# A change to a kernel

A Trainium2 kernel in raw Bass. Each change is traced through the code before it is run; then its result is given, and at the end why.

## The inputs

From the reference program:

~~~python
D_MODEL = 1024
BATCH = 1
SEQ = 512
DEPTH = 1
HEAD_DIM = 64
SB_HEADS = 8
SA_HEADS = 8
SA_KV_HEADS = 2
IDX_HEADS = 8
IDX_DIM = 32
TOPK_MAX = 256
Q_BLOCK = 128
D_FF = 4 * D_MODEL
EPS = 1e-6
SB_W = SB_HEADS * HEAD_DIM
SA_QW = SA_HEADS * HEAD_DIM
SA_KVW = SA_KV_HEADS * HEAD_DIM
IDX_QW = IDX_HEADS * IDX_DIM
SPLIT_SIZES = (SB_W, SB_W, SB_W, SA_QW, SA_KVW, SA_KVW, IDX_QW, IDX_DIM, IDX_HEADS, D_MODEL, D_MODEL)
PROJ_W = SB_W * 3 + SA_QW + 2 * SA_KVW + IDX_QW + IDX_DIM + IDX_HEADS + 2 * D_MODEL
kernel_name = "hybrid_stickbreak_dsa_gated_block"
_drawn_inputs = setup_inputs
def setup_inputs(seed: int = 0) -> dict:
    key = jax.random.key(seed)
    ks = jax.random.split(key, 16)
    L = DEPTH
    def nrm(k, shape, fan_in):
        return jax.random.normal(k, shape, jnp.float32) * (fan_in ** -0.5)
    def gain(k, shape):
        return 1.0 + 0.02 * jax.random.normal(k, shape, jnp.float32)
    return {
        "x": jax.random.normal(ks[0], (BATCH, SEQ, D_MODEL), jnp.float32),
        "norm_mix": gain(ks[1], (L, D_MODEL)),
        "w_in": nrm(ks[2], (L, D_MODEL, PROJ_W), D_MODEL),
        "q_norm_sb": gain(ks[3], (L, HEAD_DIM)),
        "k_norm_sb": gain(ks[4], (L, HEAD_DIM)),
        "q_norm_sa": gain(ks[5], (L, HEAD_DIM)),
        "k_norm_sa": gain(ks[6], (L, HEAD_DIM)),
        "w_branch_sb": nrm(ks[7], (L, SB_W, D_MODEL), SB_W),
        "w_branch_sa": nrm(ks[8], (L, SA_QW, D_MODEL), SA_QW),
        "w_out": nrm(ks[9], (L, D_MODEL, D_MODEL), D_MODEL),
        "norm_mlp": gain(ks[10], (L, D_MODEL)),
        "w_ff1": nrm(ks[11], (L, D_MODEL, D_FF), D_MODEL),
        "w_ff2": nrm(ks[12], (L, D_FF, D_MODEL), D_FF),
    }
def setup_inputs(seed=0):
    import zlib
    import numpy as np
    out = dict(_drawn_inputs(seed))
    spreads = {}
    factors = {'q_norm_sb': 8.0, 'k_norm_sb': 8.0, 'q_norm_sa': 8.0, 'k_norm_sa': 8.0, 'norm_mlp': 3.367}
    for name, (base, spread) in spreads.items():
        noise = np.random.default_rng([zlib.crc32(name.encode()), seed]).standard_normal(out[name].shape)
        drawn = base * np.exp(spread * noise) if base else spread * noise
        out[name] = __import__('jax').numpy.asarray(drawn.astype(out[name].dtype))
    for name, factor in factors.items():
        out[name] = (out[name] * factor).astype(out[name].dtype)
    return out
~~~

## The kernel

This version passes the check below. Parts that the changes do not touch are left out, as marked.

~~~python
from contextlib import ExitStack
import concourse.bass as bass
from concourse import mybir
ALU = mybir.AluOpType
ACT = mybir.ActivationFunctionType
AX = mybir.AxisListType
F32 = mybir.dt.float32
F32R = mybir.dt.float32r
I32 = mybir.dt.int32
BF16 = mybir.dt.bfloat16
P = 128
S = 512
D = 1024
FF = 4 * D
TB = S // P
KD = D // P
# ... lines 17 to 25 left out
C_QSB, C_KSB, C_VSB, C_QSA, C_KVI = 0, 512, 1024, 1536, 2048
C_KW = 2560
C_GATE = 2600
RAW, CUT, SLAB = 4, 2, 2048
GROUPS = [C_KVI, C_QSB, C_KSB, C_QSA, C_VSB]
KVI, QSB, KSB, QSA, VSB = range(5)
SL_PROJ = 0
SL_GATE = SL_PROJ + 2 * len(GROUPS)
SL_BR = SL_GATE + 8
SL_OUT = SL_BR + 4
SL_FF = SL_OUT + 4
FG = 8
A11, S2, A12, S1, S4, S3, A22 = range(7)
HI = [A11, A12, S1, S2, S3, S4, A22]
LAST_BANK = [0, 1, 4, 5, 6, 7, 2, 3, 0]
# ... lines 41 to 47 stand in the diff
    with ctx:
        def sb(name, shape, dt, where=ctx):
            return where.enter_context(nc.sbuf_tensor(name, shape, dt))
        def sem(name):
            return ctx.enter_context(nc.semaphore(name))
        early = ExitStack()
        kv_sb = sb("kv_sb", [P, 2, 4, S], F32, early)
        kT_sb, v_sb = kv_sb[:, 0], kv_sb[:, 1]
# ... lines 56 to 63 left out
        b_hi = sb("b_hi", [P, KD, S], F32R, late)
        b_lo = sb("b_lo", [P, KD, S], F32R, late)
        cut3_hi = sb("cut3_hi", [P, SLAB], F32R, late)
        cut3_lo = sb("cut3_lo", [P, SLAB], F32R, late)
        late.close()
        sb("under_attention_and_mlp", [P, 24, S], F32)
        cut_hi = sb("cut_hi", [P, CUT, SLAB], F32R)
        cut_lo = sb("cut_lo", [P, CUT, SLAB], F32R)
        a_hi = sb("a_hi", [P, KD, S], F32R)
        a_lo = sb("a_lo", [P, KD, S], F32R)
        raw = sb("raw", [P, RAW, SLAB], F32)
# ... lines 75 to 96 left out
        ident_b, mask_b = const_b[:, 0, :], const_b[:, 1, :]
        cold_b = sb("cold_b", [P, S], BF16)
# ... lines 99 to 115 left out
        x_tok = gates[:, 0:8, :].rearrange("p (m a) b -> p m (a b)", m=TB)
        xres = x_tok
# ... lines 118 to 126 left out
        raw_f, raw_w = [raw[:, (SL_FF + j) % RAW, :] for j in (0, 1)], [raw[:, (SL_FF + j) % RAW, :] for j in (2, 3)]
# ... lines 128 to 136 left out
        home4 = [(pair(cut_hi[:, s, a:a + 1024]), pair(cut_lo[:, s, a:a + 1024])) for s in range(2) for a in (0, 1024)]
# ... lines 138 to 146 left out
        kw_raw = lg[:, 0, 0:320].rearrange("p (k c) -> p k c", k=KD)
# ... lines 148 to 151 left out
        kw_both = sp_hi[:, 0:104 * KD].rearrange("p (k c) -> p k c", k=KD)
        kw_hi, kw_gap, kw_lo = kw_both[:, :, 0:40], kw_both[:, :, 40:64], kw_both[:, :, 64:104]
# ... lines 154 to 162 left out
        ps = ctx.enter_context(nc.psum_tensor("ps", [P, 8 * S], F32))
        def bank(j, a=0, b=S):
            return ps[:, j * S + a:j * S + b]
        x_in = [sem(f"x_in{j}") for j in range(TB)]
        x2_in = [sem(f"x2_in{j}") for j in range(TB)]
        mix_row_in = sem("mix_row_in")
        one_row_made = sem("one_row_made")
        mix_spread = sem("mix_spread")
        mlp_gain_in = sem("mlp_gain_in")
        gains_in = sem("gains_in")
        half_in = [sem(f"half_in{j}") for j in range(2)]
        half_hi = sem("half_hi")
        half_cut = sem("half_cut")
        kw_in = sem("kw_in")
        raw_in = [sem(f"raw_in{j}") for j in range(RAW)]
        hi_done = sem("hi_done")
        lo_done = sem("lo_done")
        half_done = sem("half_done")
        pool_self = sem("pool_self")
        dve_self = sem("dve_self")
        act_self = sem("act_self")
        ident_done = sem("ident_done")
        const_made = sem("const_made")
        const_cut = sem("const_cut")
# ... lines 187 to 194 left out
        row_scaled = sem("row_scaled")
        nt_done = sem("nt_done")
        nt_hi = sem("nt_hi")
        nt_cut = sem("nt_cut")
        proj_done = sem("proj_done")
        sq_done = sem("sq_done")
        ss_done = sem("ss_done")
        hr_done = sem("hr_done")
        proj_out = sem("proj_out")
        tr_done = sem("tr_done")
# ... lines 205 to 210 stand in the diff
        ix_ready = sem("ix_ready")
        wT_done = sem("wT_done")
        w_ready = sem("w_ready")
        rel_done = sem("rel_done")
        relu_done = sem("relu_done")
        score_done = sem("score_done")
        causal_done = sem("causal_done")
# ... lines 218 to 269 left out
        def rows(w, r0, nk, c0, nc_):
            return w[r0:r0 + nk * P, c0:c0 + nc_].rearrange("(k p) c -> p k c", p=P)
        x_d = x[0]
        win, wsb, wsa, wout, wf1, wf2 = w_in[0], w_branch_sb[0], w_branch_sa[0], w_out[0], w_ff1[0], w_ff2[0]
        def slab_source(i):
            if i < SL_GATE:
                g, half = divmod(i - SL_PROJ, 2)
                return [(0, P, 4, rows(win, half * 512, 4, GROUPS[g], 512))]
            if i < SL_BR:
                return [(0, P, 8, rows(win, 0, 8, C_GATE + 256 * (i - SL_GATE), 256))]
            if i < SL_OUT:
                q = i - SL_BR
                c0 = 512 * (q // 2)
                if q % 2 == 0:
                    return [(0, P, 4, rows(wsb, 0, 4, c0, 512))]
# ... lines 285 to 287 left out
            return [(0, P, 4, rows(wout, half * 512, 4, n * 512, 512))]
        def slab_arrived(i):
            n = sum(len(slab_source(j)) for j in range(i % RAW, i + 1, RAW))
            return raw_in[i % RAW], 16 * n
        def slab_used(i):
            if i < SL_GATE:
                g, half = divmod(i - SL_PROJ, 2)
                return (proj_done, 4 * g + 4) if half or g == 0 else (half_done, g)
            if i < SL_BR:
                return gate_done, 2 * (i - SL_GATE) + 2
            if i < SL_OUT:
                return br_done, 4 * (i - SL_BR) + 4
            n, half = divmod(i - SL_OUT, 2)
            return (wo_done, 4 * n + 4) if half or n == 1 else (half_done, len(GROUPS))
        def ff_arrived(j, g):
            return raw_in[(SL_FF + j) % RAW], 16 * g + slab_arrived(SL_FF - RAW + j)[1] + 16
        def ff_slab(n, half):
            if isinstance(n, int) and n == 0 and half == 0:
                return cut3_hi[:, :], cut3_lo[:, :]
            return cut_hi[:, half, :], cut_lo[:, half, :]
        def prod_end(g, q):
            return 14 * g + 2 * q + 2
        def cut_slot(i, part, k, nk):
            w = SLAB // nk
            return part[:, i % CUT, k * w:(k + 1) * w]
        def act_cut(i, part=0, parts=1):
            if part == 0:
                nc.scalar.wait_ge(*slab_arrived(i))
                if i >= CUT:
                    nc.scalar.wait_ge(*slab_used(i - CUT))
            w = SLAB // parts
            cut = nc.scalar.activation(cut_slot(i, cut_hi, part, parts), raw[:, i % RAW, part * w:(part + 1) * w], ACT.Copy)
            if part == parts - 1:
                cut.then_inc(hi_done, 1)
        def dve_cut(i, part=0, parts=1):
            nc.vector.wait_ge(hi_done, i + 1)
            w = SLAB // parts
            cut = nc.vector.tensor_tensor(cut_slot(i, cut_lo, part, parts), raw[:, i % RAW, part * w:(part + 1) * w],
                                          cut_slot(i, cut_hi, part, parts).bitcast(F32), ALU.subtract)
            if part == parts - 1:
                cut.then_inc(lo_done, 1)
        def stationary_weights(i, k, nk, col, dst, rhs_hi, rhs_lo, start, stop):
            w_hi = cut_slot(i, cut_hi, k, nk)[:, col:col + P]
            w_lo = cut_slot(i, cut_lo, k, nk)[:, col:col + P]
# ... lines 332 to 334 left out
        def moving_weights(i, k, dst, l_hi, l_lo, start, stop):
            w_hi, w_lo = cut_slot(i, cut_hi, k, 4), cut_slot(i, cut_lo, k, 4)
# ... lines 337 to 343 left out
        def sa_head(n):
            r, g = divmod(n % 8, SAKV)
            return GQ * g + r
        block = ctx.enter_context(nc.Block())
        @block.sync
        def _(sp):
            def load(i):
# ... lines 351 to 357 stand in the diff
            sp.dma_start(x_tok[:, 0, :], x_d[0:P, :]).then_inc(x_in[0], 16)
            def load_half(i, hf):
# ... lines 360 to 367 stand in the diff
            for m in range(2, TB):
                sp.dma_start(x_tok[:, m, :], x_d[m * P:(m + 1) * P, :]).then_inc(x_in[m], 16)
            for j, g in enumerate((q_norm_sb, k_norm_sb, q_norm_sa, k_norm_sa)):
                sp.dma_start(gain_rows[j:j + 1, :].rearrange("o (a b) -> o a b", b=HD),
                             g.unsqueeze(1).to_broadcast([1, 2, HD])).then_inc(gains_in, 16)
            sp.dma_start(kw_raw, rows(win, 0, 8, C_KW, 40)).then_inc(kw_in, 16)
            for i in range(2, 6):
                load(i)
            sp.wait_ge(kix_out, 1)
            for quad in range(4):
                p = slice(IXD * quad, IXD * quad + IXD)
                sp.dma_start(k_in[p, :], k_parts[quad % 2][0:IXD, :].bitcast(F32)).then_inc(ix_stacked, 16)
            sp.wait_ge(tr_out, 4)
            for quad in range(4):
                p = slice(IXD * quad, IXD * quad + IXD)
                for h in range(4):
                    sp.dma_start(q_in[p, h::4, :],
# ... lines 385 to 387 left out
            for m in range(TB):
                sp.wait_ge(mg_cut, 4 * (m // 2) + 4)
                if m == 2:
                    sp.dma_start(mlp_gain, norm_mlp.to_broadcast([P, D])).then_inc(mlp_gain_in, 16)
                sp.dma_start(xres[:, m, :], x_d[m * P:(m + 1) * P, :]).then_inc(x2_in[m], 16)
            def load_f(n, half):
                j = (SL_FF + half) % RAW
                sp.dma_start(raw[:, j, :].rearrange("p (k c) -> p k c", k=8),
                             wf1[:, bass.ds(512 * n + 256 * half, 256)].rearrange("(k p) c -> p k c", p=P)
                             ).then_inc(raw_in[j], 16)
            def load_w(n, half):
                j = (SL_FF + 2 + half) % RAW
                sp.dma_start(raw[:, j, :].rearrange("p (j c) -> p j c", j=2),
                             wf2[bass.ds(512 * n, 512), :].rearrange("(j h p) c -> h p j c", h=2, p=P)[half]
                             ).then_inc(raw_in[j], 16)
            for half in range(2):
                sp.wait_ge(lo_done, SL_FF - RAW + half + 1)
                load_f(0, half)
            for half in range(2):
                sp.wait_ge(lo_done, SL_FF - 2 + half + 1)
                load_w(0, half)
            sp.wait_ge(f_lo, 1)
            load_f(1, 0)
            sp.wait_ge(f_lo, 2)
            load_f(1, 1)
            def load_round(g, f0=True, rest=True):
                if f0:
                    sp.wait_ge(f_lo, 2 * g + 3)
                    load_f(g + 2, 0)
                if rest:
                    sp.wait_ge(r_lo, 7 * g + 1)
                    load_w(g + 1, 0)
                    if f0:
                        sp.wait_ge(f_lo, 2 * g + 4)
                        load_f(g + 2, 1)
                    sp.wait_ge(r_lo, 7 * g + 5)
                    load_w(g + 1, 1)
            load_round(0)
            with sp.Fori(1, FG - 2) as g:
                load_round(g)
            load_round(FG - 2, f0=False)
            for v, (m, c0, c1) in enumerate(OUT_PARTS):
                sp.wait_ge(x_final, v + 1)
                sp.dma_start(out[0, m * P:(m + 1) * P, c0:c1], xres[:, m, c0:c1]).then_inc(y_out, 16)
            sp.wait_ge(y_out, 16 * len(OUT_PARTS))
        @block.gpsimd
        def _(pool):
            count = [0]
            def link(ins):
                count[0] += 1
                ins.then_inc(pool_self, 1)
                pool.wait_ge(pool_self, count[0])
            pool.memset(minus_half[:, :], -0.5)
            pool.memset(one_row, 1.0).then_inc(one_row_made, 1)
            link(pool.memset(ident[:, :], 0.0))
# ... lines 443 to 446 left out
            link(pool.memset(const_f[:, 2, :], 0.0))
            pool.affine_select(out=const_f[:, 0, :], in_=const_f[:, 0, :], compare_op=ALU.is_ge, fill=0.0, base=0,
                               pattern=[[-1, P]], channel_multiplier=1)
            pool.affine_select(out=const_f[:, 2, :], in_=const_f[:, 2, :], compare_op=ALU.is_gt, fill=MASKED, base=0,
                               pattern=[[1, P]], channel_multiplier=-1).then_inc(const_made, 1)
            def rows_rsqrt(m):
                pool.wait_ge(row_sq, m + 1)
                link(pool.tensor_scalar(row_ms[:, m:m + 1], row_ss[:, m:m + 1], 1.0 / D, EPS, ALU.mult, ALU.add))
                pool.tensor_tensor(row_r[:, m:m + 1], row_ms[:, m:m + 1], minus_half[:, 0:1],
# ... lines 456 to 463 stand in the diff
            n_norm = 0
            for g in range(4):
                nh = 2 if g == KVI else 8
                for m in range(TB):
                    if g == KSB and m != 2:
                        b = (1, 2, None, 3)[m]
                        pool.wait_ge(score_done, 8 * b)
# ... lines 471 to 475 left out
                    link(pool.tensor_scalar(head_ms[:, j, 0:nh], head_ss[:, j, 0:nh], 1.0 / HD, EPS, ALU.mult, ALU.add))
# ... lines 477 to 479 left out
                if g == QSB:
                    link(pool.iota(dist_i, pattern=[[-1, S]], base=S - P, channel_multiplier=1))
                    pool.tensor_copy(dist[:, :], dist_i).then_inc(dist_done, 1)
                    link(pool.memset(topmask[0], 0.0))
# ... lines 484 to 487 left out
            for n in range(32):
# ... lines 489 to 492 left out
                if n % 8 == 0:
                    if b:
                        pool.wait_ge(mask_ready, b)
                    link(pool.tensor_scalar(bias, dist[:, (3 - b) * P:S], -0.5, None, ALU.mult))
# ... lines 497 to 506 left out
            def left_low(g, q):
                pool.wait_ge(l_hi, 7 * g + HI.index(q) + 1)
                return pool.tensor_tensor(left_lo[:, q], left[q], left_hi[:, q].bitcast(F32), ALU.subtract).then_inc(l_lo, 1)
            def left_parts(g, first=False):
# ... lines 511 to 517 left out
                pool.tensor_tensor(sum_of[S2], sum_of[S1], h11, ALU.subtract).then_inc(s_made, 1)
                left_low(g, S2)
                pool.tensor_tensor(sum_of[S3], h11, h21, ALU.subtract).then_inc(s_made, 1)
                pool.wait_ge(s_made, 4 * g + 2)
                pool.tensor_tensor(sum_of[S4], h12, sum_of[S2], ALU.subtract).then_inc(s_made, 1)
# ... lines 523 to 527 left out
            for c in range(4):
                pool.wait_ge(hid_hi, c + 1)
                pool.tensor_tensor(left_lo[:, c], pair(hid[:, c, :]), left_hi[:, c].bitcast(F32), ALU.subtract).then_inc(hid_lo, 1)
        @block.scalar
        def _(act):
            A = nc.scalar.activation
            def norm_square(m, src, junk):
                A(junk, src, ACT.Square, accum_out=row_ss[:, m:m + 1]).then_inc(row_sq, 1)
            def norm_hi(u, dst):
                m, hf = divmod(u % 8, 2)
# ... lines 538 to 546 stand in the diff
                act.wait_ge(x_in[m], 16)
                if m >= 1:
# ... lines 549 to 557 stand in the diff
                    act_half(1)
                    act.wait_ge(raw_in[1], 16)
                    act_cut(1, 1, 2)
                else:
                    norm_hi(2 * m - 2, a_hi)
                    norm_hi(2 * m - 1, a_hi)
            norm_hi(6, a_hi)
            norm_hi(7, a_hi)
            act.wait_ge(gain_t, 1)
            A(gain[:, :], bank(7, 0, 4), ACT.Copy).then_inc(gain_ready, 1)
            act.wait_ge(gain_ready, 1)
            for j in (0, 2):
                A(gain[:, j:j + 1], gain[:, j:j + 1], ACT.Copy, scale=HD ** -0.5).then_inc(gain_ready, 1)
            act.wait_ge(kw_in, 16)
            A(kw_hi, kw_raw, ACT.Copy).then_inc(kw_hi_done, 1)
            def square(n):
# ... lines 574 to 577 left out
                w = P if g == KVI else S
                A(slot(2)[:, 0:w], bank(m, 0, w), ACT.Square).then_inc(sq_done, 1)
            def turned(n):
# ... lines 581 to 583 left out
                if g == KVI:
                    A(k_sa[:, t], bank(b, 0, P), ACT.Copy, scale=gain[:, 3:4])
                    A(q_parts[0][:, :, t], bank(b, P, 3 * P).rearrange("p (a b) -> p a b", a=2),
                      ACT.Copy).then_inc(qix_hi, 1)
                else:
                    dst, gj = {QSB: (q_sb, 0), KSB: (kT_sb, 1), QSA: (qT_sa, 2)}[g]
                    A(dst[:, :, t], bank(b).rearrange("p (a b) -> p a b", a=4), ACT.Copy,
                      scale=gain[:, gj:gj + 1]).then_inc(tr_out, 1)
            def index_start():
                act.wait_ge(wT_done, 1)
                A(w_tok[:, :, :], bank(7, 0, TB * IXH).rearrange("p (a b) -> p a b", a=TB), ACT.Copy,
                  scale=IXH ** -0.5).then_inc(w_ready, 1)
                act.wait_ge(ix_stacked, 20 * 16)
                A(q_stack[:, 0:4, :], q_in[:, 0:4, :], ACT.Copy).then_inc(ix_ready, 1)
            def index_relus(part, cut=None):
                for u in range(4 * part, 4 * part + 4):
# ... lines 600 to 603 left out
                    A(rel[u % 2][:, 0:w], bank(6 + u % 2, 0, w), ACT.Relu, scale=IXD ** -0.5).then_inc(relu_done, 1)
                    if cut is not None:
                        act_cut(cut, u % 4, 4)
            for g in range(5):
                if g == KVI:
                    for m in range(3):
                        square(m)
                else:
                    if g == QSB:
                        act.wait_ge(gain_ready, 3)
                    for m in range(TB):
# ... lines 615 to 621 stand in the diff
                        if g == KSB:
                            index_relus(2 + m, 2 * g + 2 if m == 1 else None)
                        square(4 * g + m)
                if g == KVI:
                    act.wait_ge(kix_done, 1)
                    A(kw_low[0:40, :], bank(6)[64:104, :], ACT.Copy).then_inc(kix_low, 1)
                if g == QSB:
                    index_start()
                if g < VSB:
                    act_cut(2 * g + 3)
            def zset(h):
                return ps[:, 3 * (h % 2) * S:3 * (h % 2) * S + ZW]
            def decay(h):
# ... lines 635 to 638 left out
                A(buf, zset(h), ACT.Abs).then_inc(act_self, 1)
                act.wait_ge(act_self, 2 * h + 1)
                A(buf, buf, ACT.Exp, scale=-1.0).then_inc(act_self, 1)
            def log_of_decay(h):
                buf = lg[:, h % 2, :]
                act.wait_ge(act_self, 2 * h + 2)
                A(buf, buf, ACT.Ln, bias=1.0).then_inc(ln_done, 1)
            def gate_out(f):
                act.wait_ge(gate_done, f + 1)
                A(gates[:, f, :], bank(gate_bank(f)), ACT.Exp, scale=-1.0).then_inc(gate_exp, 1)
            glns = [0]
            def gate_sigmoid(f):
                act.wait_ge(gate_exp, f + 1)
                A(gates[:, f, :], gates[:, f, :], ACT.Ln, bias=1.0).then_inc(gate_ln, 1)
                glns[0] += 1
                act.wait_ge(gate_ln, glns[0])
                A(gates[:, f, :], gates[:, f, :], ACT.Exp, scale=-1.0).then_inc(gsb_ready if f < 8 else gsa_ready, 1)
            for c in range(SBH // 2):
                if c:
                    act_cut(SL_GATE + 1 + c)
# ... lines 659 to 664 left out
                if c == 0:
                    act_cut(SL_GATE + 1)
# ... lines 667 to 669 left out
                for h in (2 * c, 2 * c + 1):
                    act.wait_ge(tri_done, h + 1)
                    A(weights[h % 2], zset(h), ACT.Exp).then_inc(a_done, 1)
                gate_out(2 * c + 1)
            for n in range(32 + 2):
                if n < 32:
                    w, j = (n // 8 + 1) * P, n % 4
                    act.wait_ge(smax_done, n + 1)
                    A(sa_s[j][:, 0:w], sa_s[j][:, 0:w], ACT.Exp, bias=snmax[:, j:j + 1], scale=-1.0,
                      accum_out=sum_p[:, j:j + 1]).then_inc(p_done, 1)
                if n >= 2:
# ... lines 681 to 687 left out
                    A(pT[u % 2][:, q % 2, 0:b + 1, q % 4 // 2, :],
                      bank(2 + q % 2, 0, (b + 1) * P).rearrange("p (a b) -> p a b", b=P), ACT.Copy).then_inc(pt_out, 1)
                    if q % 4 == 0 and q:
                        gate_out(7 + q // 4)
                if n % 8 in (2, 4) and n < 32:
                    act_cut(SL_GATE + 5 + n // 8, n % 8 // 2 - 1, 2)
# ... lines 694 to 700 left out
            for c in range(8):
                if c == 4:
                    act.wait_ge(osa_out, 8)
                A(b_hi[:, c, :], (oT_sb if c < 4 else qT_sa)[:, c % 4, :], ACT.Copy).then_inc(o_hi, 1)
            gate_out(15)
            gate_sigmoid(15)
            act_cut(SL_BR + 1)
            for q in range(4):
                if q < 4:
                    act_cut(SL_BR + 2 + q)
                if q % 2:
                    for j in range(4):
                        f = 4 * (q // 2) + j
                        act.wait_ge(mg_sum, f + 1)
                        A(a_hi[:, f, :], gates[:, f, :], ACT.Copy).then_inc(mg_hi, 1)
            act_cut(SL_OUT + 2)
            act_cut(SL_OUT + 3)
            def f_high(n, half):
                act.wait_ge(*ff_arrived(half, n))
                A(ff_slab(n, half)[0], raw_f[half], ACT.Copy).then_inc(f_hi, 1)
# ... lines 721 to 735 left out
            def relu(n, c, first=False):
# ... lines 737 to 740 left out
                A(hid[:, c, :], ff1_bank(c, first), ACT.Relu).then_inc(f1_relu, 1)
            def left_high(n, q, first=False):
# ... lines 743 to 748 left out
                A(left_hi[:, q], left[q], ACT.Copy).then_inc(l_hi, 1)
# ... lines 750 to 752 left out
            def right_high(g, q, first=False):
# ... lines 754 to 759 left out
                elif not (first and q == S2):
                    back, user = home_of[q]
                    act.wait_ge(prod_done, prod_end(g + back, user))
                A(home[q][0], right[q], ACT.Copy).then_inc(r_hi, 1)
            def hidden_high(c):
                act.wait_ge(f1_sq, 4 * (FG - 1) + c + 1)
                act.wait_ge(prod_done, prod_end(FG - 2, c))
                A(left_hi[:, c], pair(hid[:, c, :]), ACT.Copy).then_inc(hid_hi, 1)
            def last_high(u):
# ... lines 769 to 773 left out
                A(home_last[u][0], last_right[u], ACT.Copy).then_inc(last_hi, 1)
# ... lines 775 to 822 left out
            act_round(FG - 2, final=True)
            act_last_end(FG - 2)
        @block.vector
        def _(dve):
            count = [0]
            def link(ins):
                count[0] += 1
# ... lines 830 to 839 stand in the diff
            def norm_scale(m, dst, src, g):
                dve.wait_ge(row_ready, m + 1)
                V.scalar_tensor_tensor(out=dst, in0=src, scalar=row_r[:, m:m + 1], in1=g,
                                       op0=ALU.mult, op1=ALU.mult).then_inc(row_scaled, 1)
            def norm_lo(u, hi, lo):
                m, hf = divmod(u % 8, 2)
                at = (slice(None), slice(4 * hf, 4 * hf + 4), slice(m * P, (m + 1) * P))
# ... lines 847 to 864 stand in the diff
                norm_lo(2 * m - 1, a_hi, a_lo)
                norm_scale(m, x_tok[:, m, :], x_tok[:, m, :], mix_gain)
            norm_lo(6, a_hi, a_lo)
            norm_lo(7, a_hi, a_lo)
            dve.wait_ge(kw_hi_done, 1)
            V.tensor_tensor(kw_lo, kw_raw, kw_hi.bitcast(F32), ALU.subtract).then_inc(kw_cut, 1)
            def topk_steps():
                for b in range(1, TB):
                    dve.wait_ge(causal_done, b)
                    for r in range(TOPK // 8):
                        link(V.max(best8[:, :], topmask[b]))
                        link(V.match_replace(out=topmask[b], in_to_replace=best8[:, :], in_values=topmask[b],
# ... lines 877 to 884 left out
            def head_sums(n):
                g, m = divmod(n, TB)
                nh = 2 if g == KVI else 8
# ... lines 888 to 892 left out
            def head_scaled(n):
                g, m = divmod(n, TB)
                nh = 2 if g == KVI else 8
# ... lines 896 to 899 left out
                if g == KVI:
# ... lines 901 to 911 left out
            def index_scores(part, cut=None):
                for u in range(4 * part, 4 * part + 4):
# ... lines 914 to 922 left out
                    if cut is not None:
                        dve_cut(cut, u % 4, 4)
            for g in range(5):
                if g == KVI:
# ... lines 927 to 931 left out
                if g == QSB:
                    for m in range(TB):
                        dve.wait_ge(qix_hi, m + 1)
                        t = slice(m * P, (m + 1) * P)
                        V.tensor_tensor(q_parts[1][:, :, t], bank(4 + m % 2, P, 3 * P).rearrange("p (a b) -> p a b", a=2),
                                        q_parts[0][:, :, t].bitcast(F32), ALU.subtract).then_inc(tr_out, 1)
                        if m == 1:
                            dve_cut(2 * KVI + 3)
                if g == KSB:
# ... lines 941 to 947 stand in the diff
                        dve.wait_ge(kix_low, 1)
                        link(V.tensor_tensor(kw_sb[0:40, :], bank(6)[0:40, :], kw_low[0:40, :], ALU.add))
                        link(V.tensor_copy(k_parts[0][0:IXD, :], kw_sb[0:IXD, :]))
                        V.tensor_tensor(k_parts[1][0:IXD, :], kw_sb[0:IXD, :], k_parts[0][0:IXD, :].bitcast(F32),
                                        ALU.subtract).then_inc(kix_out, 1)
                    if g == KSB:
                        for m in range(TB):
# ... lines 955 to 959 left out
                    for m in range(2 if g in (KVI, KSB) else 0, TB):
                        if g in (QSB, QSA) or m == 3:
                            head_sums(4 * g + m)
                        if g == QSB and m == 3:
# ... lines 964 to 966 left out
                        if g >= KSB:
# ... lines 968 to 974 left out
                if g in (KSB, QSA):
                    dve_cut(2 * g + 3)
                if g in (KSB, QSA):
# ... lines 978 to 980 left out
            def softplus(h):
                buf = lg[:, h % 2, :]
                dve.wait_ge(ln_done, h + 1)
                link(V.scalar_tensor_tensor(out=buf, in0=zset(h), scalar=0.0, in1=buf, op0=ALU.max, op1=ALU.add))
            def softplus_cut(h):
# ... lines 986 to 988 left out
                link(V.tensor_copy(sp_hi[:, :], buf))
                V.tensor_tensor(sp_lo[:, :], buf, sp_hi[:, :].bitcast(F32), ALU.subtract).then_inc(sp_done, 1)
# ... lines 991 to 1008 left out
            for c in range(SBH // 2):
# ... lines 1010 to 1014 left out
                dve_cut(SL_GATE + 1 + c)
# ... lines 1016 to 1021 left out
            for n in range(2, 32 + 2):
# ... lines 1023 to 1027 left out
                link(V.reciprocal(rcp_l[:, j:j + 1], sum_p[:, j:j + 1]))
# ... lines 1029 to 1032 left out
                if n % 8 in (5, 6) and n < 32:
                    dve_cut(SL_GATE + 5 + n // 8, n % 8 - 5, 2)
# ... lines 1035 to 1037 left out
            for c in range(8):
                dve.wait_ge(o_hi, c + 1)
                V.tensor_tensor(b_lo[:, c, :], (oT_sb if c < 4 else qT_sa)[:, c % 4, :],
                                b_hi[:, c, :].bitcast(F32), ALU.subtract).then_inc(o_cut, 1)
            dve_cut(SL_BR + 1)
            for q in range(4):
                dve_cut(SL_BR + 2 + q)
# ... lines 1045 to 1049 left out
                if q % 2:
                    for j in range(4):
                        f = 4 * (q // 2) + j
                        dve.wait_ge(mg_hi, f + 1)
                        V.tensor_tensor(a_lo[:, f, :], gates[:, f, :], a_hi[:, f, :].bitcast(F32),
                                        ALU.subtract).then_inc(mg_cut, 1)
# ... lines 1056 to 1058 left out
            dve_cut(SL_OUT + 2)
# ... lines 1060 to 1063 left out
            dve_cut(SL_OUT + 3)
            def f_low(n, half):
                dve.wait_ge(f_hi, 2 * n + half + 1)
                hi, lo = ff_slab(n, half)
                V.tensor_tensor(lo, raw_f[half], hi.bitcast(F32), ALU.subtract).then_inc(f_lo, 1)
# ... lines 1069 to 1072 left out
            def second_scale(m):
                norm_scale(TB + m, xn2[m % 2], xres[:, m, :], mlp_gain)
# ... lines 1075 to 1097 left out
            def right_low(g, q):
                dve.wait_ge(r_hi, 7 * g + q + 1)
                hi, lo = home[q]
                V.tensor_tensor(lo, right[q], hi.bitcast(F32), ALU.subtract).then_inc(r_lo, 1)
            def t1_t3(g, first=False):
# ... lines 1103 to 1106 left out
                V.tensor_tensor(t1, b12, b11, ALU.subtract).then_inc(t_made, 1)
                dve.wait_ge(*ff_arrived(3, g))
                V.tensor_tensor(t3, b22, b12, ALU.subtract).then_inc(t_made, 1)
            def t2_made(g, first=False):
# ... lines 1111 to 1113 left out
                V.tensor_tensor(t2, b22, t1, ALU.subtract).then_inc(t_made, 1)
            def t4_made(g):
                dve.wait_ge(t_made, 4 * g + 3)
                dve.wait_ge(r_lo, 7 * g + 2)
                V.tensor_tensor(t4, b21, t2, ALU.subtract).then_inc(t_made, 1)
# ... lines 1119 to 1121 left out
            def drain(g, q, first=False, last=False):
                back, wrote = WROTE[q]
                for t in range(2):
# ... lines 1125 to 1127 left out
                    elif not (first and back):
# ... lines 1129 to 1178 left out
            def last_low(u):
                dve.wait_ge(last_hi, u + 1)
                hi, lo = home_last[u]
                V.tensor_tensor(lo, last_right[u], hi.bitcast(F32), ALU.subtract).then_inc(last_lo, 1)
# ... lines 1183 to 1205 left out
            dve_round_end(0, first=True)
            with dve.Fori(1, FG - 2) as g:
                dve_round(g)
                dve_round_end(g)
            dve_round(FG - 2)
            dve_last_end(FG - 2)
        @block.tensor
# ... lines 1213 to 1221 stand in the diff
                        t = T.transpose(bank(4 + u % 2, k * P, (k + 1) * P),
                                        src[:, (4 * hf + k) * P:(4 * hf + k + 1) * P], ident[:, :])
# ... lines 1224 to 1237 stand in the diff
            def project_part(g, half, m, between=None, first=False):
                for k in range(4):
                    kk, t = 4 * half + k, slice(m * P, (m + 1) * P)
# ... lines 1241 to 1257 stand in the diff
                        if g == VSB and m == 2:
                            pe.wait_ge(relu_done, 24)
                    u0 = 4 * (4 * half + m - 2)
                    if index and u0 == 0:
                        pe.wait_ge(ix_ready, 2)
                        pe.wait_ge(w_ready, 1)
                    mm = project_part(g, half, m, (lambda k: index_logits(u0 + k)) if index and u0 >= 0 else None)
                    if half == 1:
                        mm.then_inc(proj_done, 1)
                    elif m == TB - 1:
                        mm.then_inc(half_done, 1)
                    if half == 0:
                        turn(4 * (g - 1) + m)
            def turn(n):
                g, m = divmod(n, TB)
                pe.wait_ge(proj_out, n + 1)
                if n >= 2:
                    pe.wait_ge(tr_out, n - 1)
                for k in range(3 if g == KVI else 4):
# ... lines 1277 to 1283 stand in the diff
                pe.wait_ge(nt_cut, 2 * m + 2)
                project_part(KVI, 0, m)
                if m == 1:
                    norm_turn(2, x_tok[:, 2, :])
                project_part(KVI, 1, m).then_inc(proj_done, 1)
                if m == 1:
                    norm_turn(3, x_tok[:, 3, :])
                if m == 2:
                    pe.wait_ge(gains_in, 64)
                    T.transpose(bank(7, 0, 4), gain_rows[:, :], ident[0:4, 0:4]).then_inc(gain_t, 1)
            pe.wait_ge(kw_cut, 1)
            for k in range(KD):
                T.matmul(bank(6)[0:104, :], kw_both[:, k, :], a_hi[:, k, :], start=(k == 0), stop=(k == KD - 1),
                         skip_group_check=True)
                mm = T.matmul(bank(6)[0:40, :], kw_hi[:, k, :], a_lo[:, k, :], start=False, stop=(k == KD - 1),
                              skip_group_check=True)
            mm.then_inc(kix_done, 1)
            def index_weights():
                pe.wait_ge(kix_out, 1)
                for m in range(TB):
                    t = T.transpose(bank(7, m * IXH, (m + 1) * IXH), kw_sb[32:40, m * P:(m + 1) * P], ident[32:40, 32:40])
                t.then_inc(wT_done, 1)
            def index_logits(u):
# ... lines 1307 to 1309 left out
                T.matmul(bank(6 + u % 2, 0, (b + 1) * P), q_stack[:, h, b * P:(b + 1) * P],
                         k_stack[:, 0:(b + 1) * P], start=True, stop=True).then_inc(rel_done, 1)
            for g in range(1, 5):
                if g == KSB:
                    index_weights()
                project(g, 0, g == KSB)
                project(g, 1, g == KSB)
# ... lines 1317 to 1320 left out
            def logits(c):
                if c:
                    pe.wait_ge(a_done, 2 * c)
                for i in range(4):
                    for h in (2 * c, 2 * c + 1):
                        p = slice(64 * (h % 2), 64 * (h % 2) + 64)
                        T.matmul(zt(h, i), kT_sb[p, c, i * P:(i + 1) * P], q_sb[p, c, i * P:S],
                                 start=(i != 3), stop=False, skip_group_check=True)
                for h in (2 * c, 2 * c + 1):
                    for i in range(4):
                        mm = T.matmul(zt(h, i)[:, 0:P], ident_b, mask_b, start=False, stop=False, skip_group_check=True)
                    mm.then_inc(z_done, 1)
            def sum_later(h):
                pe.wait_ge(sp_done, h + 1)
                for i in range(4):
                    for j in range(i, 4):
                        a = ZCOL[j]
                        if j == 3:
                            mm = T.matmul(zt(h, i, j), tri_f if i == j else ones_f, lg[:, h % 2, a:a + P],
                                          start=False, stop=True, skip_group_check=True)
                            continue
                        for part in (sp_hi, sp_lo):
                            mm = T.matmul(zt(h, i, j), tri_r if i == j else ones_r, part[:, a:a + (4 - j) * P],
                                          start=False, stop=False, skip_group_check=True)
                mm.then_inc(tri_done, 1)
            def weighted_values(c):
# ... lines 1347 to 1351 left out
                for i in range(4):
                    for h in (2 * c, 2 * c + 1):
                        p0 = 64 * (h % 2)
                        mm = T.matmul(bank(6, i * P, S)[p0:p0 + 64, :], v_sb[:, i, h * HD:(h + 1) * HD],
# ... lines 1356 to 1358 left out
            def gate(f, k0=0, k1=KD):
                i = SL_GATE + f // 2
                if k0 == 0:
                    slab_ready(i)
                    if f < 2:
                        pe.wait_ge(proj_out, 19 + f)
                    elif f < 9:
                        pe.wait_ge(gate_exp, f)
                    elif f == 9:
# ... lines 1368 to 1370 left out
                for k in range(k0, k1):
                    mm = stationary_weights(i, k, KD, (f % 2) * P, bank(gate_bank(f)), a_hi[:, k, :], a_lo[:, k, :],
                                            start=(k == 0), stop=(k == KD - 1))
                if k1 == KD:
                    mm.then_inc(gate_done, 1)
            def sa_scores(pair):
# ... lines 1377 to 1379 left out
                for g in range(SAKV):
                    p = slice(64 * g, 64 * g + 64)
                    T.matmul(bank(g, 0, (b + 1) * P), qT_sa[p, r, b * P:(b + 1) * P],
                             k_sa[p, 0:(b + 1) * P], start=True, stop=True).then_inc(s_done, 1)
            pe.wait_ge(const_cut, 1)
# ... lines 1385 to 1404 left out
            def sa_turn(n):
# ... lines 1406 to 1409 left out
                for i in range(b + 1):
                    t = T.transpose(bank(2 + n % 2, i * P, (i + 1) * P), sa_s[n % 4][:, i * P:(i + 1) * P], ident[:, :])
                t.then_inc(pt_done, 1)
            def sa_values(u):
# ... lines 1414 to 1417 left out
                for i in range(b + 1):
                    for g in range(SAKV):
                        mm = T.matmul(bank(4 + u % 2, 0, 2 * P)[64 * g:64 * g + 64, :], v_sa[:, i, 64 * g:64 * g + 64],
# ... lines 1421 to 1439 left out
            for q in range(4):
                i = SL_BR + q
                slab_ready(i)
# ... lines 1443 to 1462 left out
            slab_ready(SL_OUT)
# ... lines 1464 to 1467 left out
            slab_ready(SL_OUT + 1)
# ... lines 1469 to 1473 left out
            slab_ready(SL_OUT + 3)
# ... lines 1475 to 1481 left out
            def ff1_part(n, c, a, b, into=None):
                w_hi, w_lo = ff_slab(n, c // 2)
                dst = bank(6 + c % 2 if into is None else into, a, b)
                for k in range(KD):
                    w = slice(256 * k + (c % 2) * P, 256 * k + (c % 2) * P + P)
                    T.matmul(dst, w_hi[:, w], b_hi[:, k, a:b], start=(k == 0), stop=False)
                    T.matmul(dst, w_hi[:, w], b_lo[:, k, a:b], start=False, stop=False)
                    mm = T.matmul(dst, w_lo[:, w], b_hi[:, k, a:b], start=False, stop=(k == KD - 1))
# ... lines 1490 to 1497 left out
            def product(g, q, first=False):
# ... lines 1499 to 1503 left out
                for t in range(2):
                    if not (first and back):
                        pe.wait_ge(drained, 14 * (g + back) + 2 * before + t + 1)
                    for j in range(2):
                        l_h, l_l = (part[:, q, j, t * P:(t + 1) * P] for part in (left_hi, left_lo))
                        dst = bank(BANK[q] + t)
                        T.matmul(dst, l_h, hi[:, j, :], start=opens and j == 0, stop=False, skip_group_check=True)
                        T.matmul(dst, l_h, lo[:, j, :], start=False, stop=False, skip_group_check=True)
                        mm = T.matmul(dst, l_l, hi[:, j, :], start=False, stop=(j == 1), skip_group_check=True)
# ... lines 1513 to 1543 left out
            for v, (m, c0, c1) in enumerate(OUT_PARTS):
# ... lines 1545 to 1549 left out
                elif u == 8:
# ... lines 1551 to 1553 left out
                for c in range(4):
# ... lines 1555 to 1560 left out
                    T.matmul(dst, l_h, hi, start=(c == 0), stop=False)
                    T.matmul(dst, l_h, lo, start=False, stop=False)
                    mm = T.matmul(dst, l_l, hi, start=False, stop=(c == 3))
# ... lines 1564 to 1585 left out
~~~

## The check

Each version is built for the chip and then run in the instruction-level simulator with its race detector on. The run must end, and the outputs must be finite and agree with the reference within bounds. A version can fail by a data race, a semaphore race, a deadlock, NaN or inf, wrong values, a read of memory that it has not written, or a refusal by the build. The simulator fills memory that was never written with NaN and refuses most reads of bytes that still belong to an earlier tile.

## Change 1, to the kernel above

~~~diff
--- before.py
+++ after.py
@@ -41,7 +41,7 @@
 OUT_PARTS = [(u % TB, 512 * (u // TB), 512 * (u // TB) + 512) for u in range(7)] + [(3, 512, 768), (3, 768, 1024)]
 ZCOL = [0, 512, 1024, 896]
 ZW = 1280
-WARM = (4, 3)
+WARM = (6, 5, 7)
 def block_kernel(nc, x, norm_mix, w_in, q_norm_sb, k_norm_sb, q_norm_sa, k_norm_sa,
                  w_branch_sb, w_branch_sa, w_out, norm_mlp, w_ff1, w_ff2, out):
     ctx = ExitStack()
@@ -205,6 +205,7 @@
         tr_out = sem("tr_out")
         kix_done = sem("kix_done")
         kix_low = sem("kix_low")
+        cold_made = sem("cold_made")
         kix_out = sem("kix_out")
         qix_hi = sem("qix_hi")
         ix_stacked = sem("ix_stacked")
@@ -351,7 +352,7 @@
                 if i >= RAW:
                     sp.wait_ge(lo_done, i - RAW + 1)
                 if i == RAW + 1:
-                    sp.wait_ge(half_cut, 2)
+                    sp.wait_ge(half_cut, 3)
                 for p0, np_, nk, src in slab_source(i):
                     dst = raw[p0:p0 + np_, i % RAW, :].rearrange("p (k c) -> p k c", k=nk)
                     sp.dma_start(dst, src).then_inc(raw_in[i % RAW], 16)
@@ -360,8 +361,12 @@
                 dst = raw[:, i, :].rearrange("p (k c) -> p k c", k=4)
                 sp.dma_start(dst[:, 2 * hf:2 * hf + 2, :], rows(win, 512 * i + 256 * hf, 2, GROUPS[KVI], 512)
                              ).then_inc(raw_in[i] if hf else half_in[i], 16)
-            load_half(0, 0)
+            def load_quarter(k):
+                sp.dma_start(raw[:, 0, k * 512:(k + 1) * 512], rows(win, P * k, 1, GROUPS[KVI], 512).rearrange("p k c -> p (k c)")
+                             ).then_inc(half_in[0], 16)
+            load_quarter(0)
             sp.dma_start(x_tok[:, 1, :], x_d[P:2 * P, :]).then_inc(x_in[1], 16)
+            load_quarter(1)
             load_half(0, 1)
             load_half(1, 0)
             load_half(1, 1)
@@ -456,8 +461,8 @@
                                    ALU.pow).then_inc(row_ready, 1)
             for m in range(TB):
                 if m == 2:
-                    pool.wait_ge(half_hi, 2)
-                    pool.wait_ge(half_cut, 1)
+                    pool.wait_ge(half_hi, 3)
+                    pool.wait_ge(half_cut, 2)
                     pool.tensor_tensor(cut_slot(1, cut_lo, 0, 2), raw[:, 1, 0:SLAB // 2],
                                        cut_slot(1, cut_hi, 0, 2).bitcast(F32), ALU.subtract).then_inc(half_cut, 1)
                 rows_rsqrt(m)
@@ -538,9 +543,16 @@
                 act.wait_ge(nt_done, u + 1)
                 A(dst[:, 4 * hf:4 * hf + 4, m * P:(m + 1) * P],
                   bank(4 + u % 2).rearrange("p (a b) -> p a b", a=4), ACT.Copy).then_inc(nt_hi, 1)
+            def act_quarter(k):
+                act.wait_ge(half_in[0], 16 * k + 16)
+                A(cut_slot(0, cut_hi, k, 4), raw[:, 0, k * 512:(k + 1) * 512], ACT.Copy).then_inc(half_hi, 1)
             def act_half(i):
-                act.wait_ge(half_in[i], 16)
-                A(cut_slot(i, cut_hi, 0, 2), raw[:, i, 0:SLAB // 2], ACT.Copy).then_inc(half_hi, 1)
+                if i == 1:
+                    act.wait_ge(half_in[1], 16)
+                else:
+                    act.wait_ge(*slab_arrived(i))
+                    act.wait_ge(*slab_used(i - CUT))
+                A(cut_slot(i, cut_hi, 0, 2), raw[:, i % RAW, 0:SLAB // 2], ACT.Copy).then_inc(half_hi, 1)
             act.dma_start(mix_row, norm_mix).then_inc(mix_row_in, 16)
             nc.scalar.preload_act_table_set("natural_log_exp_and_others")
             for m in range(TB):
@@ -549,9 +561,10 @@
                     act.wait_ge(row_sq, m)
                 norm_square(m, x_tok[:, m, :], slot(SQ, 2))
                 if m == 0:
-                    act_half(0)
+                    act_quarter(0)
                 elif m == 1:
                     norm_hi(0, a_hi)
+                    act_quarter(1)
                     act.wait_ge(raw_in[0], 16)
                     act_cut(0, 1, 2)
                     norm_hi(1, a_hi)
@@ -615,7 +628,10 @@
                         if g == KSB and m >= 2:
                             index_relus(m - 2)
                         turned(4 * (g - 1) + m)
-                if g != KSB:
+                if g == KVI:
+                    act_half(2)
+                    act_cut(2, 1, 2)
+                elif g != KSB:
                     act_cut(2 * g + 2)
                 if g < 4:
                     for m in range(3 if g == KVI else 0, TB):
@@ -830,10 +846,10 @@
                 ins.then_inc(dve_self, 1)
                 dve.wait_ge(dve_self, count[0])
             V = nc.vector
+            link(V.memset(cold_b[:, :], 0.0))
+            V.tensor_copy(kw_gap, cold_b[:, 0:24 * KD].rearrange("p (k c) -> p k c", k=KD)).then_inc(cold_made, 1)
             dve.wait_ge(ident_done, 1)
             dve.wait_ge(const_made, 1)
-            link(V.memset(cold_b[:, :], 0.0))
-            V.tensor_copy(kw_gap, cold_b[:, 0:24 * KD].rearrange("p (k c) -> p k c", k=KD))
             V.tensor_copy(const_r[:, :, :], const_f[:, 0:2, :])
             V.tensor_copy(ident_b, ident[:, :])
             V.tensor_copy(mask_b, mask_f).then_inc(const_cut, 1)
@@ -847,18 +863,20 @@
                 dve.wait_ge(nt_hi, u + 1)
                 V.tensor_tensor(lo[at], bank(4 + u % 2).rearrange("p (a b) -> p a b", a=4), hi[at].bitcast(F32),
                                 ALU.subtract).then_inc(nt_cut, 1)
-            def dve_half(i):
-                dve.wait_ge(half_hi, i + 1)
-                V.tensor_tensor(cut_slot(i, cut_lo, 0, 2), raw[:, i, 0:SLAB // 2], cut_slot(i, cut_hi, 0, 2).bitcast(F32),
-                                ALU.subtract).then_inc(half_cut, 1)
+            def dve_quarter(k):
+                dve.wait_ge(half_hi, k + 1)
+                V.tensor_tensor(cut_slot(0, cut_lo, k, 4), raw[:, 0, k * 512:(k + 1) * 512],
+                                cut_slot(0, cut_hi, k, 4).bitcast(F32), ALU.subtract).then_inc(half_cut, 1)
             mix_gain = ps[:, 6 * S:8 * S]
             dve.wait_ge(mix_spread, 1)
-            norm_scale(0, x_tok[:, 0, :], x_tok[:, 0, :], mix_gain)
-            dve_half(0)
+            for hf in range(2):
+                norm_scale(0, x_tok[:, 0, hf * S:(hf + 1) * S], x_tok[:, 0, hf * S:(hf + 1) * S], bank(6 + hf))
+            dve_quarter(0)
             norm_lo(0, a_hi, a_lo)
+            dve_quarter(1)
             dve_cut(0, 1, 2)
+            norm_scale(1, x_tok[:, 1, :], x_tok[:, 1, :], mix_gain)
             norm_lo(1, a_hi, a_lo)
-            norm_scale(1, x_tok[:, 1, :], x_tok[:, 1, :], mix_gain)
             dve_cut(1, 1, 2)
             for m in range(2, TB):
                 norm_lo(2 * m - 2, a_hi, a_lo)
@@ -941,7 +959,12 @@
                     dve.wait_ge(w_ready, 1)
                     index_scores(0, 2 * QSB + 3)
                     index_scores(1)
-                if g != KSB:
+                if g == KVI:
+                    dve.wait_ge(half_hi, 4)
+                    V.tensor_tensor(cut_slot(2, cut_lo, 0, 2), raw[:, 2, 0:SLAB // 2],
+                                    cut_slot(2, cut_hi, 0, 2).bitcast(F32), ALU.subtract).then_inc(half_cut, 1)
+                    dve_cut(2, 1, 2)
+                elif g != KSB:
                     dve_cut(2 * g + 2)
                 if g < 4:
                     if g == KVI:
@@ -1213,9 +1236,9 @@
         def _(pe):
             T = nc.tensor
             def norm_turn(m, src):
-                pe.wait_ge(row_scaled, m + 1)
                 for hf in range(2):
                     u = 2 * m + hf
+                    pe.wait_ge(row_scaled, 1 + hf if m == 0 else m + 2)
                     if u >= 2:
                         pe.wait_ge(nt_cut, u - 1)
                     for k in range(4):
@@ -1224,14 +1247,15 @@
                     t.then_inc(nt_done, 1)
             def keep_warm(n):
                 for _ in range(n):
-                    T.matmul(bank(3), ident_b, cold_b[:, :], start=True, stop=True)
+                    T.matmul(bank(3), cold_b[:, 0:P], cold_b[:, :], start=True, stop=True)
+            pe.wait_ge(cold_made, 1)
+            keep_warm(WARM[0])
             pe.wait_ge(one_row_made, 1)
             pe.wait_ge(mix_row_in, 16)
             for hf in range(2):
                 mm = T.matmul(bank(6 + hf), one_row, mix_row[:, hf * S:(hf + 1) * S], start=True, stop=True)
             mm.then_inc(mix_spread, 1)
-            pe.wait_ge(const_cut, 1)
-            keep_warm(WARM[0])
+            keep_warm(WARM[1])
             pe.wait_ge(ident_done, 1)
             def slab_ready(i):
                 pe.wait_ge(lo_done, i + 1)
@@ -1241,17 +1265,24 @@
                     if first and k == 0:
                         if half:
                             norm_turn(1, x_tok[:, 1, :])
-                        pe.wait_ge(half_cut, half + 1)
+                        pe.wait_ge(half_cut, 3 if half else 1)
                         pe.wait_ge(nt_cut, half + 1)
+                    if first and k == 1 and not half:
+                        pe.wait_ge(half_cut, 2)
                     if first and k == 2:
                         slab_ready(half)
+                    if (g, half, m, k) == (QSB, 0, 0, 2):
+                        slab_ready(SL_PROJ + 2 * QSB)
                     mm = moving_weights(SL_PROJ + 2 * g + half, k, bank(proj_bank(g, m)), a_hi[:, kk, t], a_lo[:, kk, t],
                                         start=(kk == 0), stop=(kk == 7))
                     if between is not None:
                         between(k)
                 return mm
             def project(g, half, index=False):
-                slab_ready(SL_PROJ + 2 * g + half)
+                if (g, half) == (QSB, 0):
+                    pe.wait_ge(half_cut, 4)
+                else:
+                    slab_ready(SL_PROJ + 2 * g + half)
                 for m in range(3 if g == VSB and half else TB):
                     if half == 0:
                         pe.wait_ge(proj_out, 4 * (g - 1) + m + 1)
@@ -1277,7 +1308,7 @@
                     t = T.transpose(bank(4 + n % 2, k * P, (k + 1) * P), tok[n % 2][:, k * P:(k + 1) * P], ident[:, :])
                 t.then_inc(tr_done, 1)
             norm_turn(0, x_tok[:, 0, :])
-            keep_warm(WARM[1])
+            keep_warm(WARM[2])
             project_part(KVI, 0, 0, first=True)
             project_part(KVI, 1, 0, first=True).then_inc(proj_done, 1)
             for m in range(1, TB):
~~~

### Trace

1. Hunks in order.
- `WARM` becomes three counts, and `cold_made` is a new semaphore.
- SP: the gate before `load(5)` is `half_cut` 3. Slab 0's first half arrives as two quarter DMAs on `half_in[0]`, with the `x_tok[:, 1, :]` load between them.
- Pool: waits become `half_hi` 3 and `half_cut` 2.
- ACT: `act_quarter`, `act_half` generalised to slab 2, two quarters at m = 0 and 1, and slab 2 cut in two halves.
- DVE: `cold_b` and `kw_gap` move before the constant waits, `norm_scale(0)` is split by halves, quarters replace `dve_half(0)`, `norm_scale(1)` moves before `norm_lo(1)`, and slab 2 is cut in halves.
- PE: `norm_turn` waits on `row_scaled`, warm-up uses `cold_b` for both operands, and there are new `half_cut` waits for KVI and QSB.

2. Early warm-up. DVE runs `link(V.memset(cold_b...))`, which waits for its completion, then the `kw_gap` copy with `cold_made` +1. PE waits `cold_made` 1, then reads `cold_b[:, 0:P]` and `cold_b[:, :]`, both bf16 and written. The output is 512 fp32 columns in bank 3, one bank. `const_cut` is no longer waited on at the start. Does something before logits need it? The norm transposes use `ident`, covered by `ident_done`, and `pe.wait_ge(const_cut, 1)` is still printed ahead of the `ident_b`/`tri` work. `kw_gap` is in `sp_hi`; its reader `kw_both` waits `kw_cut`, a later DVE increment. Whether pool's early buffers share that address is in left-out lines. Nothing printed shows a conflict.

3. `row_scaled` counts. DVE increments 1 and 2 for the halves of m = 0, 3 for m = 1, 4 for m = 2 and 5 for m = 3. PE waits 1 (hf 0), 2 (hf 1), then m+2: 3, 4, 5. Half hf is columns hf*512 to hf*512+512, and transposes read `(4*hf+k)*P`, the same columns. `bank(6 + hf)` holds the matching half of the gain. For the second norm, `norm_scale(TB + m)` gives 6 and up, which `norm_turn(TB+m)` would match with m+2. Its call is left out.

4. Deadlock walk of the start. ACT: square 0, quarter 0, square 1 (needs `x_in[1]`), `norm_hi(0)`, quarter 1, `act_cut(0,1,2)`, `norm_hi(1)`, `act_half(1)`, `act_cut(1,1,2)`. DVE: scale 0 twice, quarter 0, `norm_lo(0)`, quarter 1, `dve_cut(0)`, `norm_scale(1)`, `norm_lo(1)`. `norm_scale(1)` needs `row_ready` 2, from pool after `row_sq` 2, which ACT posts before `norm_hi(0)`. PE's u = 2 needs `nt_cut` 1 and u = 3 needs `nt_cut` 2. The first comes from `norm_lo(0)`, and the second from `norm_lo(1)`, which needs only `nt_hi` 2. No cycle appears.

5. `half_hi` is posted only by ACT: quarter 0 → 1, quarter 1 → 2, slab 1 half → 3, slab 2 half → 4. DVE waits 1 and 2, pool 3, DVE 4. The meanings agree.

6. `half_cut` has two writers. DVE posts 1 and 2. Pool waits 2, then posts 3. DVE posts 4 after `half_hi` 4. Could DVE's slab 2 post stand in for pool's 3? `act_half(2)` waits `slab_used(0)` = `(proj_done, 4)`, and PE reaches that only after its `half_cut` 3 wait in KVI half 1, m = 0. At that point only pool can have supplied the third increment. Ordered.

7. Slab 2's slots. ACT writes `cut_hi` slot 0 after `proj_done` 4, and the `cut_lo` write follows it through `half_hi` 4. `dve_cut(2,1,2)` waits `hi_done` 3 and posts `lo_done` 3. PE's QSB half 0 waits `half_cut` 4 for k = 0, 1, then `slab_ready(2)` at m = 0, k = 2; later m reuse it. Slab 6 overwrites raw slot 2 after `lo_done` 3, behind both DVE reads. The load of slab 5 into raw slot 1 waits `half_cut` 3, which covers pool's read.

8. Quarter geometry. `raw[:, 0, k*512:(k+1)*512]` is [128, 512], and `cut_slot(0, ·, k, 4)` has w = 512, the same columns. The source `rows(win, P*k, 1, ...)` is [128, 1, 512] flattened with a size-one middle dimension: the right values if the builder merges a unit dimension. Nothing printed decides against it.

9. Quarter arrival. SP issues `load_quarter(0)`, the x row load and `load_quarter(1)` with no wait between them. Both quarters do `.then_inc(half_in[0], 16)`. ACT does `act.wait_ge(half_in[0], 16 * k + 16)`, so 16 for k = 0. Does 16 identify quarter 0? By the Trainium skill's DMA page, a DMA's 16 is made of single increments from up to 16 independently finishing engines, and two DMAs in flight sharing a semaphore can satisfy a threshold before the first has landed. Each transfer spans 128 partitions, thus k = 16 engines. With 15 engines of quarter 0 done and one having also finished quarter 1, the count is 16 while a quarter-0 share is missing. `act_quarter(0)` then reads `raw[:, 0, 0:512]` too soon.

10. Is there another order? ACT first waits `x_in[0]` and `x_in[1]` only at m = 0 and m = 1 respectively. Neither orders the read in `act_quarter(0)`: the `x_in[0]` load is issued before quarter 0, and ACT waits `x_in[1]` only after `act_quarter(0)`. The second quarter's DMA is not gated on the first wait. The old code had one 16 increment on `half_in[0]`, so its wait named one DMA. The k = 1 wait for 32 is a full total and is sound.

11. Other sharing. `half_in[1]` still gets one DMA and `raw_in[0]` gets one before `load(4)`, which is gated by `lo_done` 1. `gains_in` is waited at its full 64. Only the first quarter wait is ambiguous.

12. Weighing. Handshake counts, slot reuse and start order hold. The fault is the partial wait on `half_in[0]`, whose value 16 can be met by increments of two unordered DMAs, with an unordered read of `raw` behind it. It is the first DMA wait in the slab pipeline. The forecast is a semaphore race report. The remaining doubt is whether the detector treats same-queue DMAs as ordered.

Verdict before the run: it fails with a semaphore race (chance of passing: 23 in 100).

### Result

The version failed with a semaphore race.

~~~text
SemaphoreRace: Activation (I-581) waits for semaphore $113 half_in0 >= 16, which can be met by SP (I-53) (incremented it to 16) and also by SP (I-55) (incremented it to 32): on hardware the wait may pass after either.
~~~

## Trying a fix

Steps 9 and 12 found this fault. The message's `half_in0` is `half_in[0]`, and Activation (I-581) is the wait for 16 in `act_quarter(0)`. SP (I-53) and SP (I-55) are the two quarter loads. Each load needs its own semaphore; `half_in[1]` belongs to slab 1, so a third is added.

~~~diff
--- before.py
+++ after.py
@@ -171,5 +171,5 @@
         mlp_gain_in = sem("mlp_gain_in")
         gains_in = sem("gains_in")
-        half_in = [sem(f"half_in{j}") for j in range(2)]
+        half_in = [sem(f"half_in{j}") for j in range(3)]
         half_hi = sem("half_hi")
         half_cut = sem("half_cut")
@@ -364,5 +364,5 @@
             def load_quarter(k):
                 sp.dma_start(raw[:, 0, k * 512:(k + 1) * 512], rows(win, P * k, 1, GROUPS[KVI], 512).rearrange("p k c -> p (k c)")
-                             ).then_inc(half_in[0], 16)
+                             ).then_inc(half_in[2 * k], 16)
             load_quarter(0)
             sp.dma_start(x_tok[:, 1, :], x_d[P:2 * P, :]).then_inc(x_in[1], 16)
@@ -545,5 +545,5 @@
                   bank(4 + u % 2).rearrange("p (a b) -> p a b", a=4), ACT.Copy).then_inc(nt_hi, 1)
             def act_quarter(k):
-                act.wait_ge(half_in[0], 16 * k + 16)
+                act.wait_ge(half_in[2 * k], 16)
                 A(cut_slot(0, cut_hi, k, 4), raw[:, 0, k * 512:(k + 1) * 512], ACT.Copy).then_inc(half_hi, 1)
             def act_half(i):
~~~

Quarter 0 now posts only to `half_in[0]` and quarter 1 only to `half_in[2]`, so each wait for 16 is the full total of one DMA, and both loads can still be in flight together. The patch costs one more semaphore; the total in use rests partly on left-out lines. A second fault may have been hidden, in the moved `kw_gap` write or the two writers of `half_cut`, but the printed orders hold, so a pass is likely. Chance of passing: 80 in 100.

The patched version passed the check.

The pass confirms that the semaphore race is gone and that the check found nothing behind it; the patched version was not run on a chip. The patch cures the fault at the cost of one semaphore, and both quarter loads may still be in flight together. "Each load needs its own semaphore" is too strong: SP could wait for 16 on `half_in[0]` before `load_quarter(1)`, which would give up that overlap.

## Why change 1 failed

By the Trainium skill's DMA page, a DMA's 16 is up to 16 single increments from engines that finish independently, and nothing orders DMAs across engines, so with two DMAs in flight on one semaphore a count below their full total names no one DMA. A chip could be harmed: ACT could copy parts of `raw[:, 0, 0:512]` that have not landed. The original kernel was protected by issuing one DMA, `load_half(0, 0)`, on `half_in[0]`.

The trace in hindsight. The forecast before the first run was right, and steps 9 and 12 decided it. Step 10 rightly excluded an order through `x_in`, and correctly left the wait for 32 alone, since 32 is the full total of both DMAs.

Recounted and holding: `row_scaled` 1, 2, 3, 4, 5; `half_hi` 1 to 4; `half_cut` 1 and 2 from DVE, 3 from Pool, 4 from DVE.

Step 2's `kw_gap` placement and step 3's second norm rested on left-out lines; step 8's flattened source rested on a guess about the builder. The patched version keeps all three, so the simulator's pass settles them for the check only. The message settles step 12's doubt: the detector does not treat the two SP loads as ordered.

To carry over. When one DMA is split into several that share a semaphore, check every wait below the full total: unless the later DMA is issued only after that wait has passed, or only after the increments that the wait counts have all arrived, its engines' increments can complete the count before the earlier data has landed.
